# A change to a kernel

A Trainium2 kernel in raw Bass. Each change is traced through the code before it is run; then its result is given, and at the end why.

## The inputs

From the reference program:

~~~python
D_MODEL = 1024
BATCH = 1
SEQ = 512
DEPTH = 2
N_MIXERS = 2
EPS = 1e-6
BLOCK = 128
SWA_HEADS = 16
SWA_KV_HEADS = 2
SWA_HEAD_DIM = 64
WINDOW = 128
SWA_GROUP = SWA_HEADS // SWA_KV_HEADS
SWA_QKV_DIM = (SWA_HEADS + 2 * SWA_KV_HEADS) * SWA_HEAD_DIM
DIFF_HEADS = 8
DIFF_HEAD_DIM = 64
DIFF_QKV_DIM = 3 * DIFF_HEADS * 2 * DIFF_HEAD_DIM
D_FF = 2816
CONV_WIDTH = 3
N_A_LAYERS = (DEPTH + 1) // 2
N_B_LAYERS = DEPTH // 2
kernel_name = "hybrid_swa_sink_diffattn_alibi_convffn"
_drawn_inputs = setup_inputs
def setup_inputs(seed: int = 0) -> dict:
    key = jax.random.key(seed)
    ks = jax.random.split(key, 24)
    f32 = jnp.float32
    def nrm(k, shape, scale):
        return jax.random.normal(k, shape, f32) * scale
    def gain(k, shape):
        return 1.0 + 0.02 * jax.random.normal(k, shape, f32)
    return {
        "x": jax.random.normal(ks[0], (BATCH, SEQ, D_MODEL), f32),
        "mix_pre_g": gain(ks[1], (DEPTH, D_MODEL)),
        "mix_post_g": gain(ks[2], (DEPTH, D_MODEL)),
        "ffn_pre_g": gain(ks[3], (DEPTH, D_MODEL)),
        "ffn_post_g": gain(ks[4], (DEPTH, D_MODEL)),
        "swa_w_qkv": nrm(ks[5], (N_A_LAYERS, D_MODEL, SWA_QKV_DIM), D_MODEL ** -0.5),
        "swa_sinks": nrm(ks[6], (N_A_LAYERS, SWA_HEADS), 1.0),
        "swa_w_o": nrm(ks[7], (N_A_LAYERS, SWA_HEADS * SWA_HEAD_DIM, D_MODEL),
                        (SWA_HEADS * SWA_HEAD_DIM) ** -0.5),
        "diff_w_qkv": nrm(ks[8], (N_B_LAYERS, D_MODEL, DIFF_QKV_DIM), D_MODEL ** -0.5),
        "diff_lam_q1": nrm(ks[9], (N_B_LAYERS, DIFF_HEAD_DIM), 0.1),
        "diff_lam_k1": nrm(ks[10], (N_B_LAYERS, DIFF_HEAD_DIM), 0.1),
        "diff_lam_q2": nrm(ks[11], (N_B_LAYERS, DIFF_HEAD_DIM), 0.1),
        "diff_lam_k2": nrm(ks[12], (N_B_LAYERS, DIFF_HEAD_DIM), 0.1),
        "diff_subln_g": gain(ks[13], (N_B_LAYERS, 2 * DIFF_HEAD_DIM)),
        "diff_w_o": nrm(ks[14], (N_B_LAYERS, DIFF_HEADS * 2 * DIFF_HEAD_DIM, D_MODEL),
                         (DIFF_HEADS * 2 * DIFF_HEAD_DIM) ** -0.5),
        "ffn_w_up": nrm(ks[15], (DEPTH, D_MODEL, 2 * D_FF), D_MODEL ** -0.5),
        "ffn_conv_w": nrm(ks[16], (DEPTH, CONV_WIDTH, 2 * D_FF), CONV_WIDTH ** -0.5),
        "ffn_conv_b": nrm(ks[17], (DEPTH, 2 * D_FF), 0.01),
        "ffn_w_down": nrm(ks[18], (DEPTH, D_FF, D_MODEL), D_FF ** -0.5),
    }
def setup_inputs(seed=0):
    import zlib
    import numpy as np
    out = dict(_drawn_inputs(seed))
    spreads = {}
    factors = {'ffn_post_g': 3.284,
     'diff_lam_q1': 20.456,
     'diff_lam_k1': 49.253,
     'diff_subln_g': 40.024,
     'ffn_conv_b': 4.377,
     'diff_lam_q2': 8.0,
     'diff_lam_k2': 8.0}
    for name, (base, spread) in spreads.items():
        noise = np.random.default_rng([zlib.crc32(name.encode()), seed]).standard_normal(out[name].shape)
        drawn = base * np.exp(spread * noise) if base else spread * noise
        out[name] = __import__('jax').numpy.asarray(drawn.astype(out[name].dtype))
    for name, factor in factors.items():
        out[name] = (out[name] * factor).astype(out[name].dtype)
    return out
~~~

## The kernel

This version passes the check below. Parts that the changes do not touch are left out, as marked.

~~~python
import math
from contextlib import ExitStack
import concourse.bass as bass
from concourse import mybir
ALU = mybir.AluOpType
ACT = mybir.ActivationFunctionType
F32 = mybir.dt.float32
F32R = mybir.dt.float32r
P = 128
EPS = 1e-6
BANK = 512
HI, LO = 0, 1
# ... lines 13 to 15 left out
def build(nc, x, mix_pre_g, mix_post_g, ffn_pre_g, ffn_post_g, swa_w_qkv, swa_sinks, swa_w_o,
          diff_w_qkv, diff_lam_q1, diff_lam_k1, diff_lam_q2, diff_lam_k2, diff_subln_g, diff_w_o,
          ffn_w_up, ffn_conv_w, ffn_conv_b, ffn_w_down, out):
    _, S, D = x.shape
    KD = D // P
    TT = S // P
    DH = 64
    SWA_H = swa_sinks.shape[1]
    SWA_G = 2
    DIFF_H = D // (2 * DH)
# ... lines 26 to 28 left out
    STEPS = SWA_H // SWA_G
# ... lines 30 to 33 left out
    WIN = 128
    units = []
    def stage_units(n):
        first = len(units)
        units.extend([None] * n)
        return first
    U_QKV = [0, 0]
    U_WO, U_UP, U_DOWN = [0, 0], [0, 0], [0, 0]
    U_QKV[0] = stage_units(2 + STEPS)
    U_WO[0] = stage_units(KD)
    U_UP[0] = stage_units(2 * KF)
    U_DOWN[0] = stage_units(KF)
    U_V1 = stage_units(8)
    U_QKV[1] = stage_units(2 * DIFF_H)
    U_WO[1] = stage_units(KD)
    U_UP[1] = stage_units(2 * KF)
# ... lines 50 to 53 left out
    ring_units = [u for u in range(N_UNITS) if not held_aside(u)]
    ring_index = {u: n for n, u in enumerate(ring_units)}
    def used(u):
# ... lines 57 to 63 stand in the diff
        return 16 * sum(n_dmas(v) for v in range(u % RING, u + 1, RING))
    up_v = [ffn_w_up[i].rearrange("(k p) n -> p k n", p=P) for i in range(2)]
    down_v = [ffn_w_down[i].rearrange("(k p) n -> k p n", p=P) for i in range(2)]
# ... lines 67 to 71 left out
    out_v = out[0].rearrange("(m p) d -> m p d", p=P)
    with ExitStack() as ctx:
        top = [(nc.sbuf_base + 31) // 32 * 32]
        def place(name, cols, dt, at=None):
            off = top[0] if at is None else at
            t = nc.alloc_sbuf_tensor_at(name, [P, cols], dt, offset=off)
            if at is None:
                top[0] += cols * 4
# ... lines 80 to 102 left out
        v0_t, e = place("v0", S, F32, at=e)
# ... lines 104 to 120 left out
        hT = hT_t[:, :].rearrange("p (s k t) -> p s k t", s=2, k=KD)
# ... lines 122 to 124 left out
        xr = x_t[:, :].rearrange("p (m d) -> p m d", m=TT)
# ... lines 126 to 140 left out
        v1 = v1_t[:, :].rearrange("p (j d) -> p j d", j=TT)
# ... lines 142 to 162 left out
        r_y = small(TT)
# ... lines 164 to 178 left out
        ps_t = ctx.enter_context(nc.psum_tensor("ps", [P, 8 * BANK], F32))
        ps = ps_t[:, :].rearrange("p (b n) -> p b n", b=8)
        U_BANK, S_BANK, T_BANK, O_BANK = 0, 2, 5, 7
        NS, NT = 3, 2
        WARM_UP = 32
        ROWS_BANK = 3
        def sem(name):
            return ctx.enter_context(nc.semaphore(name))
        x_landed = [sem(f"x_landed{m}") for m in range(TT)]
        small_landed = sem("small_landed")
# ... lines 189 to 194 stand in the diff
        unit_used = sem("unit_used")
        const_made = sem("const_made")
        rows_turned = sem("rows_turned")
        conv_c_ready = sem("conv_c_ready")
# ... lines 199 to 205 left out
        x_new = sem("x_new")
# ... lines 207 to 212 left out
        h_lo = sem("h_lo")
        qk_out = sem("qk_out")
        qk_lo = sem("qk_lo")
        v_turned = sem("v_turned")
        v_out = sem("v_out")
        scores_ready = sem("scores_ready")
        scored = sem("scored")
# ... lines 220 to 244 left out
        NORMS = 5
        QK0 = [0, 2 + STEPS]
        def qk_lo_of(l, j):
            return max(j, 1) if l == 0 else 1 + STEPS + j + 1
        BLOCKS = [
# ... lines 250 to 252 left out
        S0 = [0, STEPS * len(BLOCKS[0])]
# ... lines 254 to 267 left out
        def score_cols(l, blocks, which):
            at = 0
# ... lines 270 to 272 left out
        def probs_of(l, m, n, a=0, b=None):
            b = keys_of(l, n)[1] if b is None else b
            if l == 0:
                return probs0[:, m, n, a * P:b * P]
            return probs1[:, m, CAUSAL_AT[n] + a * P:CAUSAL_AT[n] + b * P]
        def tiles_before(s):
            return TT * s
        def y_before(s):
            return TT * (s - 1)
# ... lines 282 to 286 left out
        def wait_product(eng, s, m):
            if m < TT - 1:
                eng.wait_ge(y_ready, (TT - 1) * (s - 1) + m + 1)
            else:
                last = U_WO if s % 2 else U_DOWN
                eng.wait_ge(unit_used, last[(s - 1) // 2] + (KD if s % 2 else KF))
        def tail_plan(s, next_unit):
            if s == 0:
                plan = "x0 x1 s0 h0 h1 x2 s1 x3 h2 s2 h3 s3"
            elif s == NORMS - 1:
                plan = "y0 n0 y1 n1 y2 n2 y3 n3"
            elif s % 2:
                plan = "y0 y1 n0 n1 x0 x1 h0 h1 y2 n2 s0 x2 s1 s2 h2 s3 y3 n3 x3 h3"
            else:
                plan = "y0 n0 x0 y1 n1 h0 x1 y2 n2 s0 h1 s1 x2 y3 n3 s2 s3 x3 h2 h3"
# ... lines 302 to 310 stand in the diff
        def y_banks(m):
            return ps_t[:, 2 * m * BANK:(2 * m + 2) * BANK]
        block = ctx.enter_context(nc.Block())
        @block.sync
        def _(sp):
            def free_raw(u):
                if u >= RING:
                    sp.wait_ge(w_lo, u - RING + 1)
            def load(u, dst, src):
                sp.dma_start(dst, src).then_inc(raw_landed[u % RING], 16)
            def whole(u, shape_k=KD):
                return raw[:, u % RING, :].rearrange("p (k n) -> p k n", k=shape_k)
            def load_gains(s):
                if s > 0:
                    sp.dma_start(gpost_t[:, :], post_gain(s).broadcast_to([P, D])).then_inc(gain_post_landed, 16)
                if s < NORMS - 1:
                    sp.dma_start(gpre_t[:, :], pre_gain(s).broadcast_to([P, D])).then_inc(gain_pre_landed, 16)
# ... lines 328 to 337 left out
            for m in range(TT):
                sp.dma_start(xr[:, m, :], x_v[m]).then_inc(x_landed[m], 16)
# ... lines 340 to 344 left out
            sp.dma_start(sinks, swa_sinks[0:1, :].broadcast_to([P, SWA_H])).then_inc(small_landed, 16)
            for a, v in enumerate((diff_lam_q1, diff_lam_k1, diff_lam_q2, diff_lam_k2)):
                sp.dma_start(lamv[:, a, :], v[0:1, :].broadcast_to([P, DH])).then_inc(small_landed, 16)
            sp.dma_start(subln, diff_subln_g.rearrange("a p -> p a")).then_inc(small_landed, 16)
# ... lines 349 to 360 left out
            for l in range(2):
# ... lines 362 to 376 left out
                sp.wait_ge(oT_lo, STEPS * (l + 1))
                sp.wait_ge(oT_hi, STEPS * (l + 1))
                load_gains(2 * l + 1)
                with sp.Fori(0, KF // 2) as it:
                    for j in range(4):
                        u = U_UP[l] + j
                        sp.wait_ge(w_lo, it * 4 + (u - RING + 1))
                        col = (j % 2) * FF + (j // 2) * P
                        sp.dma_start(whole(u), up_v[l][:, :, bass.ds(it * (2 * P) + col, P)]).then_inc(
                            raw_landed[u % RING], 16)
                for k in range(KF):
# ... lines 388 to 390 left out
                    if k == RING + 1:
                        sp.wait_ge(act_lo, KF * (l + 1))
# ... lines 393 to 401 stand in the diff
            def constant(ins):
                made[0] += 1
# ... lines 404 to 409 left out
            def rms_factor(sums_in, other, plus_eps, factor, ready, at, step, done, count):
                pool.wait_ge(ready, at)
                nc.gpsimd.tensor_scalar(plus_eps, sums_in, EPS, other, ALU.add, ALU.add).then_inc(step, 1)
# ... lines 413 to 435 left out
            for i in range(STEPS - 2):
                pool.wait_ge(scored, 8 * (i + 1))
                pool.wait_ge(alibi_made, 4 + max(i - 1, 0))
                t = alibi0[:, i % 2, :, :].rearrange("p g w -> p (g w)")
                nc.gpsimd.tensor_scalar(t, t, 0.5, 1.0, ALU.mult, ALU.mult).then_inc(alibi_made, 1)
# ... lines 441 to 443 left out
            pool.wait_ge(h_lo, tiles_before(3))
            pool.wait_ge(h_hi, tiles_before(3))
# ... lines 446 to 451 left out
            for h in range(DIFF_H):
                done = 8 * (STEPS + h + 1)
                if h + 1 < DIFF_H:
                    pool.wait_ge(scored, done)
                    pool.wait_ge(alibi_made, made1 + 1 + h)
                    nc.gpsimd.tensor_scalar(t, t, 0.5, 1.0, ALU.mult, ALU.mult).then_inc(alibi_made, 1)
                for n in range(TT):
                    pool.wait_ge(recip, STEPS + h + 1)
                    a = probs_of(1, 0, n)
                    nc.gpsimd.tensor_scalar(a, a, recips[:, n:n + 1], 1.0, ALU.mult, ALU.mult).then_inc(map1_scaled, 1)
# ... lines 462 to 477 left out
        def w_parts(u):
            if held_aside(u):
                return wo_aside[:, (u - U_WO[0 if u < U_V1 else 1]) % 4, :, :]
            return w_ring[:, ring_index[u] % RING, :, :]
        def free_w(eng, u):
            if not held_aside(u) and ring_index[u] >= RING:
                eng.wait_ge(unit_used, used(ring_units[ring_index[u] - RING]))
        @block.scalar
        def _(act):
            def split_hi(u):
                act.wait_ge(raw_landed[u % RING], landed(u))
                free_w(act, u)
                nc.scalar.activation(w_parts(u)[:, HI, :], raw[:, u % RING, :], ACT.Copy).then_inc(w_hi, 1)
            last_square = [None]
            def square(src, cols, total, done, count):
                if last_square[0]:
                    act.wait_ge(*last_square[0])
                nc.scalar.activation(junk_t[:, cols], src, ACT.Square, scale=D ** -0.5, accum_out=total).then_inc(done, 1)
                last_square[0] = (done, count)
            def branch_square(s, m):
                wait_product(act, s, m)
                for half in range(2):
                    square(ps[:, 2 * m + half, :], slice(half * BANK, (half + 1) * BANK),
                           ss_y[:, 2 * m + half:2 * m + half + 1], y_sq, 2 * (y_before(s) + m) + half + 1)
            def x_square(s, m):
                if s == 0:
                    act.wait_ge(x_landed[m], 16)
                else:
                    act.wait_ge(x_new, y_before(s) + m + 1)
                square(xr[:, m, :], slice(0, D), ss_x[:, m:m + 1], x_sq, tiles_before(s) + m + 1)
            def hT_hi(s, m):
                act.wait_ge(x_turned, tiles_before(s) + m + 1)
                nc.scalar.activation(hT[:, HI, :, m * P:(m + 1) * P],
                                     y_banks(m).rearrange("p (k t) -> p k t", k=KD), ACT.Copy).then_inc(h_hi, 1)
            def norm_tail(s, next_unit=None):
                act_does = {"y": branch_square, "x": x_square, "h": hT_hi}
                for what, n in tail_plan(s, next_unit):
                    if what == "s":
                        split_hi(n)
# ... lines 517 to 529 stand in the diff
                ins.then_inc(qk_out, 1)
            def exp_blocks(l, i, first=0, last=8):
                order = [b for bank in BLOCKS[l] for b in bank]
                for e, (m, n) in list(enumerate(order))[first:last]:
                    act.wait_ge(scored, 8 * (STEPS * l + i) + e + 1)
                    if e == 0 and l + i > 0:
                        act.wait_ge(recip, STEPS * l + i)
                    a = probs_of(l, m, n)
# ... lines 538 to 540 left out
            def oT_hi_part(l, i):
                act.wait_ge(o_turned, STEPS * l + i + 1)
                if l == 0:
                    ins = nc.scalar.activation(oT[:, HI, i, :], ps[:, O_BANK, :], ACT.Copy)
                else:
                    ins = nc.scalar.activation(oT[:, HI, i, :], ps[:, O_BANK, :], ACT.Identity, bias=0.0, scale=sub_gain)
                ins.then_inc(oT_hi, 1)
            def probsT_out(l, i, groups):
                dst = probsT0 if l == 0 else probsT1
                for g in groups:
                    n = T0[l] + NGRP[l] * i + g
                    act.wait_ge(t_ready, n + 1)
                    b = min(4 * g + 4, len(TURNS[l]))
                    nc.scalar.activation(dst[:, 4 * g:b, :].rearrange("p b q -> p (b q)"),
# ... lines 555 to 563 stand in the diff
            nc.scalar.activation(lam_exps, lam_sums, ACT.Exp).then_inc(lam_exp, 1)
            for i in range(STEPS):
                exp_blocks(0, i)
# ... lines 567 to 572 left out
                split_steps(split_hi, MID[0][i])
# ... lines 574 to 576 left out
                if i + 1 < STEPS:
                    q_hi_out(0, 3 + i)
# ... lines 579 to 581 left out
            def ffn(l):
                def unit_step(it, j, first):
                    c, val = j // 2, j % 2
                    act.wait_ge(unit_used, it * 4 + (U_UP[l] + j + 1))
# ... lines 586 to 596 left out
                def hi_part(it, c, chunk_off):
                    act.wait_ge(gated, it * 2 + (KF * l + chunk_off + 1))
                    nc.scalar.activation(actT[:, HI, bass.ds(it * 2 + chunk_off, 1), :].rearrange("p a t -> p (a t)"),
                                         prod[:, c, :], ACT.Copy).then_inc(act_hi, 1)
                def split_ahead(it, j):
                    u = U_UP[l] + j
                    act.wait_ge(raw_landed[u % RING], it * 16 + landed(u + RING))
                    act.wait_ge(unit_used, it * 4 + (u + 1))
                    nc.scalar.activation(w_parts(u)[:, HI, :], raw[:, u % RING, :], ACT.Copy).then_inc(w_hi, 1)
                def pair(it, first):
                    for j in range(4):
                        unit_step(it, j, first)
                        if j % 2 == 0 and not (first and j == 0):
# ... lines 610 to 613 left out
                pair(0, True)
                with act.Fori(1, KF // 2) as it:
                    pair(it, False)
                hi_part(KF // 2 - 1, 1, 1)
                for u in range(U_DOWN[l], U_DOWN[l] + KF - RING):
                    split_hi(u + RING)
# ... lines 620 to 637 stand in the diff
                    act.wait_ge(o_norm_step, 5 * h)
                for n in range(TT):
                    a = on1_t[:, n * P:(n + 1) * P]
                    nc.scalar.activation(a, a, ACT.Square, scale=1.0 / 16, accum_out=ss_o[:, n:n + 1]).then_inc(o_sq, 1)
            for h in range(DIFF_H):
# ... lines 643 to 645 left out
                if h + 1 < DIFF_H:
                    k_hi_out(1, 2 * h + 2)
                split_steps(split_hi, MID[1][h])
# ... lines 649 to 651 left out
                if h + 1 < DIFF_H:
                    q_hi_out(1, 2 * h + 3)
# ... lines 654 to 661 left out
        def _(dve):
            def split_lo(u):
                dve.wait_ge(w_hi, u + 1)
                p = w_parts(u)
                nc.vector.tensor_tensor(p[:, LO, :], raw[:, u % RING, :], p[:, HI, :].bitcast(F32),
                                        ALU.subtract).then_inc(w_lo, 1)
            def branch_gain(s, m):
                if m == 0:
                    dve.wait_ge(gain_post_landed, 16 * s)
                for half in range(2):
                    dve.wait_ge(y_sq, 2 * (y_before(s) + m) + half + 1)
                    y = ps[:, 2 * m + half, :]
                    nc.vector.tensor_tensor(y, y, gpost_t[:, half * BANK:(half + 1) * BANK],
                                            ALU.mult).then_inc(y_gained, 1)
            def update_x(s, m):
# ... lines 677 to 682 stand in the diff
                n = tiles_before(s) + m + 1
                if m == 0:
                    dve.wait_ge(gain_pre_landed, 16 * (s + 1))
                if s == 0:
                    dve.wait_ge(x_landed[m], 16)
                else:
                    dve.wait_ge(x_new, y_before(s) + m + 1)
# ... lines 690 to 692 left out
                nc.vector.scalar_tensor_tensor(out=xs[:, m % 2, :], in0=xr[:, m, :], scalar=r_x[:, m:m + 1],
                                               in1=gpre_t[:, :], op0=ALU.mult, op1=ALU.mult).then_inc(x_scaled, 1)
            def hT_lo(s, m):
                dve.wait_ge(h_hi, tiles_before(s) + m + 1)
                cols = slice(m * P, (m + 1) * P)
                nc.vector.tensor_tensor(hT[:, LO, :, cols], y_banks(m).rearrange("p (k t) -> p k t", k=KD),
                                        hT[:, HI, :, cols].bitcast(F32), ALU.subtract).then_inc(h_lo, 1)
            def norm_tail(s, next_unit=None):
                dve_does = {"y": branch_gain, "n": update_x, "x": scale_x, "h": hT_lo}
                for what, n in tail_plan(s, next_unit):
                    if what == "s":
                        split_lo(n)
# ... lines 705 to 711 stand in the diff
                                                  qs[l][HALF[m], m, :].bitcast(F32), ALU.subtract)
                ins.then_inc(qk_lo, 1)
            def k_lo_part(l, j):
                dve.wait_ge(qk_out, QK0[l] + j + 1)
                for m in range(2):
                    ins = nc.vector.tensor_tensor(k_lo[l][HALF[m], :], ps[HALF[m], U_BANK + j % 2, :],
                                                  k_hi[l][HALF[m], m, :].bitcast(F32), ALU.subtract)
                ins.then_inc(qk_lo, 1)
            def bias_scores(l, i):
                e = 0
                for b, blocks in enumerate(BLOCKS[l]):
                    n_bank = S0[l] + i * len(BLOCKS[l]) + b
                    dve.wait_ge(scores_ready, n_bank + 1)
                    for w, (m, n) in enumerate(blocks):
# ... lines 726 to 731 left out
                        lo, hi = score_cols(l, blocks, w)
                        if l == 0:
                            head = m * STEPS + i
                            table = alibi0[:, i % 2, m, 2 * WIN - (hi - lo):2 * WIN]
                            least = neg_sinks[:, head:head + 1]
                        else:
# ... lines 738 to 744 stand in the diff
            def oT_lo_part(l, i):
                dve.wait_ge(oT_hi, STEPS * l + i + 1)
                hi = oT[:, HI, i, :].bitcast(F32)
                if l == 0:
                    ins = nc.vector.tensor_tensor(oT[:, LO, i, :], ps[:, O_BANK, :], hi, ALU.subtract)
                else:
                    ins = nc.vector.scalar_tensor_tensor(out=oT[:, LO, i, :], in0=ps[:, O_BANK, :], scalar=sub_gain,
                                                         in1=hi, op0=ALU.mult, op1=ALU.subtract)
# ... lines 753 to 759 left out
            for a in range(2):
                lam_op(nc.vector.tensor_tensor_reduce(lamv[:, 2 * a, :], lamv[:, 2 * a, :], lamv[:, 2 * a + 1, :],
                                                      1.0, 0.0, ALU.mult, ALU.add, lam_sums[:, a:a + 1]))
            lam_op(nc.vector.tensor_scalar(sub_gain, subln, 1.0 - LAMBDA_INIT, None, ALU.mult))
            lam_op(nc.vector.tensor_scalar(neg_sinks, sinks, -1.0, None, ALU.mult))
            dve.wait_ge(rows_turned, 1)
            nc.vector.tensor_copy(conv_c.rearrange("p l w c -> p (l w c)"),
# ... lines 767 to 774 stand in the diff
            lam_op(nc.vector.tensor_scalar(neg_lam, lam_diff, -LAMBDA_INIT, None, ALU.add))
            dve.wait_ge(lam_step, 6)
            def output0(i):
# ... lines 778 to 781 left out
                nc.vector.tensor_tensor(
                    on0_t[:, :].rearrange("p (n g d) -> p n g d", n=TT, g=SWA_G),
                    ps[:, O_BANK, :].rearrange("p (n g d) -> p n g d", n=TT, g=SWA_G),
                    recips.rearrange("p (g n) -> p n g", g=SWA_G).unsqueeze(3).broadcast_to([P, TT, SWA_G, DH]),
                    ALU.mult).then_inc(o_ready, 1)
            for i in range(STEPS):
# ... lines 788 to 793 stand in the diff
                dve.wait_ge(sink_exp, 2 * (i + 1))
                if i:
                    dve.wait_ge(recip, i)
                nc.vector.tensor_tensor(denom, sums, sink_exps, ALU.add).then_inc(denoms, 1)
# ... lines 798 to 803 left out
                split_steps(split_lo, ahead[1:] + MID[0][i])
# ... lines 805 to 808 left out
            def ffn(l):
                def taps(it, j):
# ... lines 811 to 813 left out
                    for t, s_ in ((1, conv_mid), (0, conv_done)):
# ... lines 815 to 818 left out
                        nc.vector.scalar_tensor_tensor(
                            out=conv[:, c, val, back:S], in0=ps[:, j, 0:S - back],
                            scalar=wt[:, bass.ds(it * 2 + col, 1)],
                            in1=conv[:, c, val, back:S], op0=ALU.mult, op1=ALU.add).then_inc(s_, 1)
                def gate(it, c, first):
# ... lines 824 to 827 left out
                    nc.vector.tensor_tensor(prod[:, c, :], conv[:, c, 0, :], conv[:, c, 1, :], ALU.mult).then_inc(gated, 1)
# ... lines 829 to 834 left out
                def split_ahead(it, j):
# ... lines 836 to 838 left out
                    nc.vector.tensor_tensor(p[:, LO, :], raw[:, u % RING, :], p[:, HI, :].bitcast(F32),
                                            ALU.subtract).then_inc(w_lo, 1)
                def pair(it, first):
                    for j in range(4):
                        taps(it, j)
                        if j % 2 == 0 and not (first and j == 0):
                            lo_part(it, 1 - j // 2, j // 2 - 1)
                        if j % 2 == 1:
                            gate(it, j // 2, first)
                        split_ahead(it, j)
                if l == 0:
                    dve.wait_ge(conv_c_ready, 1)
                pair(0, True)
                with dve.Fori(1, KF // 2) as it:
                    pair(it, False)
                lo_part(KF // 2 - 1, 1, 1)
                for u in range(U_DOWN[l], U_DOWN[l] + KF - RING):
                    split_lo(u + RING)
# ... lines 857 to 863 stand in the diff
            def clamp(h):
                dve.wait_ge(pv_done, STEPS + h + 1)
                if h:
                    dve.wait_ge(o_sq, 4 * h)
                nc.vector.tensor_scalar(on1_t[:, :], ps[:, O_BANK, :], 1.9e19, -1.9e19, ALU.min, ALU.max).then_inc(o_clamped, 1)
            def output1(h):
# ... lines 870 to 872 left out
                nc.vector.tensor_tensor(
                    on1_t[:, :].rearrange("p (n d) -> p n d", n=TT), ps[:, O_BANK, :].rearrange("p (n d) -> p n d", n=TT),
                    r_o.unsqueeze(2).broadcast_to([P, TT, P]), ALU.mult).then_inc(o_ready, 1)
            for h in range(DIFF_H):
                if h:
                    clamp(h - 1)
# ... lines 879 to 884 stand in the diff
                nc.vector.reciprocal(recips, sums).then_inc(recip, 1)
                dve.wait_ge(recip, STEPS + h + 1)
                nc.vector.tensor_scalar(lam_recips, recips[:, TT:2 * TT], neg_lam, None, ALU.mult).then_inc(lam_recip, 1)
                dve.wait_ge(lam_recip, h + 1)
                for n in range(TT):
                    dve.wait_ge(map1_scaled, 4 * h + n + 1)
# ... lines 891 to 899 stand in the diff
                if h + 1 < DIFF_H:
                    q_lo_part(1, 2 * h + 3)
            clamp(DIFF_H - 1)
            output1(DIFF_H - 1)
            oT_lo_part(1, DIFF_H - 1)
            norm_tail(3, U_UP[1])
# ... lines 906 to 908 left out
        def _(pe):
            def three_passes(dst, w_of, a_of, first, last, weights_stay):
                for n, (ws, as_) in enumerate(((HI, HI), (HI, LO), (LO, HI))):
                    stay, move = (w_of(ws), a_of(as_)) if weights_stay else (a_of(ws), w_of(as_))
                    mm = nc.tensor.matmul(dst, stay, move, start=first and n == 0, stop=last and n == 2)
                return mm
            def turn_x(s, m):
                pe.wait_ge(x_scaled, tiles_before(s) + m + 1)
# ... lines 917 to 928 stand in the diff
                            mm = three_passes(ps[:, banks[c], t], lambda w: p[:, w, k * P:(k + 1) * P],
                                              lambda a: hT[:, a, k, t], k == 0, k == KD - 1, True)
                        if half:
                            mm.then_inc(unit_used, 1)
                        elif c in turns:
                            turns[c]()
            def unit_product(u, bank, between={}):
                p = w_parts(u)
                for k in range(KD):
                    if k in between:
                        between[k]()
                    mm = three_passes(ps[:, bank, :], lambda s, k=k: p[:, s, k * P:(k + 1) * P],
                                      lambda s, k=k: hT[:, s, k, :], k == 0, k == KD - 1, True)
                mm.then_inc(unit_used, 1)
            def qk_unit(l, j, between={}):
# ... lines 944 to 954 stand in the diff
                banks = BLOCKS[l][2 * pair:2 * pair + 2]
                for w in range(len(banks[0])):
                    for last in (False, True):
                        for b, blocks in enumerate(banks):
                            m, n = blocks[w]
# ... lines 960 to 966 stand in the diff
                                mm.then_inc(scores_ready, 1)
            def turn_probs(l, i, groups):
                for g in groups:
# ... lines 970 to 972 left out
                    for b, (m, n, j) in enumerate(TURNS[l][4 * g:4 * g + 4]):
# ... lines 974 to 978 left out
                        mm = nc.tensor.transpose(ps[:, T_BANK + n_grp % NT, b * P:(b + 1) * P],
                                                 probs_of(l, m, n, a, a + 1), ident)
                    mm.then_inc(t_ready, 1)
            def probs_v(l, i, tiles=range(TT)):
# ... lines 983 to 985 left out
                for n in tiles:
                    for m in range(SWA_G if l == 0 else 1):
                        j0, nj = keys_of(l, n)
                        for j in range(j0, j0 + nj):
# ... lines 990 to 997 left out
                            mm = nc.tensor.matmul(dst, lhs, rhs, start=j == j0, stop=j == j0 + nj - 1)
                if tiles[-1] == TT - 1:
                    mm.then_inc(pv_done, 1)
            def turn_o(l, i):
                pe.wait_ge(o_ready, STEPS * l + i + 1)
                src = on0_t if l == 0 else on1_t
                for n in range(TT):
                    mm = nc.tensor.transpose(ps[:, O_BANK, n * P:(n + 1) * P], src[:, n * P:(n + 1) * P], ident)
                mm.then_inc(o_turned, 1)
            def token_rows(m, k, u, acts, first, last, release):
                p = w_parts(u)
                for half in range(2):
                    mm = three_passes(ps[:, 2 * m + half, :], lambda s: p[:, s, half * BANK:(half + 1) * BANK],
                                      lambda s: acts[:, s, k, m * P:(m + 1) * P], first, last, False)
                if release:
                    mm.then_inc(unit_used, 1)
                if last and not release:
                    mm.then_inc(y_ready, 1)
            def w_o_chunk(l, m, k):
                pe.wait_ge(w_lo, U_WO[l] + k + 1)
                pe.wait_ge(oT_lo, STEPS * l + k + 1)
                ends = (0, KD - 1) if m < TT - 1 else (4, 3)
                token_rows(m, k, U_WO[l] + k, oT, k == ends[0], k == ends[1], m == TT - 1)
            def last_step_and_w_o(l):
                last = STEPS - 1
                pe.wait_ge(qk_lo, qk_lo_of(l, 9 if l == 0 else 15))
                def chunks(m, ks):
                    for k in ks:
                        w_o_chunk(l, m, k)
                done = len(BLOCKS[l]) // 2 - 1
                for pair in range(1, done + 1):
                    chunks(0, (pair - 1,))
# ... lines 1030 to 1045 stand in the diff
                chunks(1, (last,))
                s = 2 * l + 1
                chunks(2, range(1, KD - 1))
                turn_x(s, 0)
                chunks(2, (KD - 1,))
                turn_x(s, 1)
                chunks(3, (4, 5, 6, 7, 0, 1))
                turn_x(s, 2)
# ... lines 1054 to 1060 stand in the diff
                        pe.wait_ge(conv_done, it * 4 + (2 * KF * l + j - 3))
                        unit_product(U_UP[l] + j, j)
                def down_chunk(k, tiles, release):
                    pe.wait_ge(w_lo, U_DOWN[l] + k + 1)
                    pe.wait_ge(act_lo, KF * l + k + 1)
                    for m in tiles:
                        token_rows(m, k, U_DOWN[l] + k, actT, k == 0, k == KF - 1, release and m == tiles[-1])
# ... lines 1068 to 1074 left out
                for m in range(TT):
                    for n, k in enumerate(range(KF - RING, KF)):
                        down_chunk(k, (m,), m == TT - 1)
                        if l == 0 and n == 1 and m >= 2:
                            turn_x(2, m - 2)
            pe.wait_ge(const_made, 3)
            for _ in range(WARM_UP):
                nc.tensor.transpose(ps[:, O_BANK, 0:P], ident, ident)
            turn_x(0, 0)
            turn_x(0, 1)
            def turn_rows():
                pe.wait_ge(small_landed, 16 * 10)
                for i in range(2):
                    for w in range(TAPS + 1):
# ... lines 1089 to 1103 stand in the diff
                if i:
# ... lines 1105 to 1136 stand in the diff
                between = {3: lambda: turn_probs(1, h, (0,)), 5: lambda: turn_probs(1, h, (1,))}
                if h:
                    between[1] = lambda: turn_o(1, h - 1)
                qk_unit(1, 2 * h + 3, between)
                turn_probs(1, h, (2,))
                probs_v(1, h)
                scores(1, h + 1, 0)
# ... lines 1144 to 1163 left out
~~~

## The check

Each version is built for the chip and then run in the instruction-level simulator with its race detector on. The run must end, and the outputs must be finite and agree with the reference within bounds. A version can fail by a data race, a semaphore race, a deadlock, NaN or inf, wrong values, a read of memory that it has not written, or a refusal by the build. The simulator fills memory that was never written with NaN and refuses most reads of bytes that still belong to an earlier tile.

## Change 1, to the kernel above

~~~diff
--- before.py
+++ after.py
@@ -57,7 +57,8 @@
         for b in U_WO:
             if b <= u < b + KD:
                 return b + (u - b - 4) % KD + 1
-        return u + 1
+        turn = {U_QKV[0] + 1: 3, U_QKV[0] + 2: 2, U_V1 + 7: U_V1 + 10, U_QKV[1]: U_V1 + 8, U_QKV[1] + 1: U_V1 + 9}
+        return turn.get(u, u + 1)
     def n_dmas(u):
         return 2 if U_QKV[0] + 2 <= u < U_WO[0] + KD else 1
     def landed(u):
@@ -189,6 +190,7 @@
         gain_post_landed = sem("gain_post_landed")
         gain_pre_landed = sem("gain_pre_landed")
         raw_landed = [sem(f"raw_landed{r}") for r in range(RING)]
+        out_ready = sem("out_ready")
         out_stored = sem("out_stored")
         w_hi = sem("w_hi")
         w_lo = sem("w_lo")
@@ -302,9 +304,9 @@
             return [(what, int(m) + (next_unit if what == "s" else 0)) for what, m in map(tuple, plan.split())]
         q1 = U_QKV[1]
         MID = [[[], [], [], [10], [12], [14], [16], []],
-               [[q1 + c for c in cs] for cs in ([6], [8], [10], [12], [14], [17], [20, 21], [])]]
+               [[q1 + c for c in cs] for cs in ([6], [8], [10], [12], [14], [17], [19, 20], [])]]
         END = [[[7], [8], [9], [11], [13], [15], [17], []],
-               [[q1 + c for c in cs] for cs in ([7], [9], [11], [13], [15, 16], [18, 19], [22, 23], [])]]
+               [[q1 + c for c in cs] for cs in ([7], [9], [11], [13], [15, 16], [18], [21, 22, 23], [])]]
         def split_steps(split, of):
             for u in of:
                 split(u)
@@ -393,9 +395,11 @@
                         sp.wait_ge(act_hi, KF * (l + 1))
                         load_gains(2 * l + 2)
             for m in range(TT):
-                sp.wait_ge(x_new, y_before(NORMS - 1) + m + 1)
-                sp.dma_start(out_v[m], xr[:, m, :]).then_inc(out_stored, 16)
-            sp.wait_ge(out_stored, 16 * TT)
+                for half in range(2):
+                    sp.wait_ge(out_ready, 2 * m + half + 1)
+                    cols = slice(half * BANK, (half + 1) * BANK)
+                    sp.dma_start(out_v[m][:, cols], xr[:, m, cols]).then_inc(out_stored, 16)
+            sp.wait_ge(out_stored, 16 * 2 * TT)
         @block.gpsimd
         def _(pool):
             made = [0]
@@ -517,13 +521,13 @@
                     elif what in act_does:
                         act_does[what](s, n)
             def q_hi_out(l, j, bank=None):
-                act.wait_ge(unit_used, U_QKV[l] + j + 1)
+                act.wait_ge(unit_used, used(U_QKV[l] + j))
                 bank = U_BANK + j % 2 if bank is None else bank
                 for m in range(2):
                     ins = nc.scalar.activation(qs[l][HALF[m], m, :], ps[HALF[m], bank, :], ACT.Copy)
                 ins.then_inc(qk_out, 1)
             def k_hi_out(l, j):
-                act.wait_ge(unit_used, U_QKV[l] + j + 1)
+                act.wait_ge(unit_used, used(U_QKV[l] + j))
                 for to in range(2):
                     for m in range(2):
                         ins = nc.scalar.activation(k_hi[l][HALF[m ^ to], m, :], ps[HALF[m], U_BANK + j % 2, :], ACT.Copy)
@@ -555,9 +559,9 @@
                                          ps[:, T_BANK + n % NT, 0:(b - 4 * g) * P], ACT.Copy).then_inc(t_taken, 1)
             norm_tail(0, 0)
             k_hi_out(0, 0)
-            act.wait_ge(unit_used, U_QKV[0] + 2)
+            q_hi_out(0, 2, bank=2)
+            act.wait_ge(unit_used, used(U_QKV[0] + 1))
             nc.scalar.activation(vT0_t[:, :], ps[:, U_BANK + 1, :], ACT.Copy).then_inc(qk_out, 1)
-            q_hi_out(0, 2, bank=2)
             for u in (4, 5, 6):
                 split_hi(u)
             act.wait_ge(lam_step, 2)
@@ -620,18 +624,20 @@
             norm_tail(1, U_UP[0])
             ffn(0)
             norm_tail(2, U_V1)
-            for c in range(8):
+            def v_copies(half):
+                act.wait_ge(unit_used, used(U_V1 + 4 * half + 3))
+                for m in range(TT):
+                    nc.scalar.activation(v1[:, m, half * BANK:(half + 1) * BANK], ps[:, 4 * half + m, :],
+                                         ACT.Copy).then_inc(v_out, 1)
+            for c in range(7):
                 split_hi(U_V1 + c + 4)
-                if c % 4 == 3:
-                    act.wait_ge(unit_used, U_V1 + c + 1)
-                    for m in range(TT):
-                        nc.scalar.activation(v1[:, m, (c // 4) * BANK:(c // 4 + 1) * BANK],
-                                             ps[:, c // 4 * 4 + m, :], ACT.Copy).then_inc(v_out, 1)
-            uq = U_QKV[1]
+                if c == 3:
+                    v_copies(0)
             k_hi_out(1, 0)
             q_hi_out(1, 1)
-            split_hi(uq + 4)
-            split_hi(uq + 5)
+            v_copies(1)
+            for c in range(3, 6):
+                split_hi(q1 + c)
             def o_squares(h):
                 act.wait_ge(o_clamped, h + 1)
                 if h:
@@ -677,6 +683,12 @@
                 n = y_before(s) + m + 1
                 dve.wait_ge(y_gained, 2 * n)
                 dve.wait_ge(y_rs, n)
+                if s == NORMS - 1:
+                    for half in range(2):
+                        x_half = xr[:, m, half * BANK:(half + 1) * BANK]
+                        nc.vector.scalar_tensor_tensor(out=x_half, in0=ps[:, 2 * m + half, :], scalar=r_y[:, m:m + 1],
+                                                       in1=x_half, op0=ALU.mult, op1=ALU.add).then_inc(out_ready, 1)
+                    return
                 nc.vector.scalar_tensor_tensor(out=xr[:, m, :], in0=y_banks(m), scalar=r_y[:, m:m + 1],
                                                in1=xr[:, m, :], op0=ALU.mult, op1=ALU.add).then_inc(x_new, 1)
             def scale_x(s, m):
@@ -705,7 +717,7 @@
                     else:
                         dve_does[what](s, n)
             def q_lo_part(l, j, bank=None):
-                dve.wait_ge(qk_out, QK0[l] + j + 1)
+                dve.wait_ge(qk_out, QK0[l] + j + 1 - (l == 0 and j == 2))
                 bank = U_BANK + j % 2 if bank is None else bank
                 for m in range(2):
                     ins = nc.vector.tensor_tensor(qs[l][HALF[1 - m], m, :], ps[HALF[m], bank, :],
@@ -738,7 +750,7 @@
                             table = bias1_t[:, S - (hi - lo):S]
                             least = 3e38
                         c = m * TT + n
-                        nc.vector.tensor_tensor_reduce(probs_of(l, m, n), ps[:, S_BANK + n_bank % NS, lo:hi], table,
+                        nc.vector.tensor_tensor_reduce(probs_of(l, m, n), ps[:, S_BANK + (n_bank - S0[l]) % NS, lo:hi], table,
                                                        -SCALE, least, ALU.add, ALU.min,
                                                        neg_max[:, c:c + 1]).then_inc(scored, 1)
                         e += 1
@@ -767,8 +779,6 @@
                                   ps[:, ROWS_BANK, 0:2 * (TAPS + 1) * 2 * KF]).then_inc(conv_c_ready, 1)
             k_lo_part(0, 0)
             q_lo_part(0, 2, bank=2)
-            dve.wait_ge(v_turned, 1)
-            nc.vector.tensor_copy(v0_t[:, :], ps[:, O_BANK, :]).then_inc(v_out, 1)
             dve.wait_ge(lam_exp, 1)
             lam_op(nc.vector.tensor_tensor(lam_diff, lam_exps[:, 1:2], lam_exps[:, 0:1], ALU.subtract))
             dve.wait_ge(lam_step, 5)
@@ -788,6 +798,9 @@
                 if i:
                     output0(i - 1)
                 bias_scores(0, i)
+                if i == 0:
+                    dve.wait_ge(v_turned, 1)
+                    nc.vector.tensor_copy(v0_t[:, :], ps[:, O_BANK, :]).then_inc(v_out, 1)
                 ahead = END[0][i - 1] if i else [4, 5, 6]
                 split_lo(ahead[0])
                 dve.wait_ge(exps, 8 * (i + 1))
@@ -857,7 +870,7 @@
             norm_tail(1, U_UP[0])
             ffn(0)
             norm_tail(2, U_V1)
-            for c in range(8):
+            for c in range(7):
                 split_lo(U_V1 + c + 4)
             k_lo_part(1, 0)
             q_lo_part(1, 1)
@@ -879,6 +892,9 @@
                 bias_scores(1, h)
                 if h:
                     output1(h - 1)
+                ahead = END[1][h - 1] if h else [q1 + 3, q1 + 4, q1 + 5]
+                if h + 1 == DIFF_H:
+                    split_lo(ahead[0])
                 dve.wait_ge(exps, 8 * (STEPS + h + 1))
                 if h:
                     dve.wait_ge(mixed, 4 * h)
@@ -891,9 +907,12 @@
                     a = probs_of(1, 0, n)
                     nc.vector.scalar_tensor_tensor(out=a, in0=probs_of(1, 1, n), scalar=lam_recips[:, n:n + 1],
                                                    in1=a, op0=ALU.mult, op1=ALU.add).then_inc(mixed, 1)
-                split_steps(split_lo, END[1][h - 1] if h else [q1 + 4, q1 + 5])
+                if h + 1 < DIFF_H:
+                    split_steps(split_lo, ahead)
                 if h:
                     oT_lo_part(1, h - 1)
+                if h + 1 == DIFF_H:
+                    split_steps(split_lo, ahead[1:])
                 if h + 1 < DIFF_H:
                     k_lo_part(1, 2 * h + 2)
                 split_steps(split_lo, MID[1][h])
@@ -917,12 +936,12 @@
                 for k in range(KD):
                     mm = nc.tensor.transpose(y_banks(m)[:, k * P:(k + 1) * P], xs[:, m % 2, k * P:(k + 1) * P], ident)
                 mm.then_inc(x_turned, 1)
-            def first_units(s, first, n, banks, turns):
+            def first_units(s, order, banks, turns):
                 half_cols = S // 2
                 for half in range(2):
                     pe.wait_ge(h_lo, tiles_before(s) + 2 * half + 2)
-                    for c in range(n):
-                        u, p = first + c, w_parts(first + c)
+                    for c, u in enumerate(order):
+                        p = w_parts(u)
                         pe.wait_ge(w_lo, u + 1)
                         t = slice(half * half_cols, (half + 1) * half_cols)
                         for k in range(KD):
@@ -944,11 +963,13 @@
                 u = U_QKV[l] + j
                 pe.wait_ge(w_lo, u + 1)
                 if j >= 2:
-                    pe.wait_ge(qk_out, QK0[l] + j - 1)
+                    pe.wait_ge(qk_out, QK0[l] + j - 1 + (l == 0))
                     pe.wait_ge(qk_lo, qk_lo_of(l, j - 2))
                 unit_product(u, U_BANK + j % 2, between)
             def scores(l, i, pair):
                 pe.wait_ge(qk_lo, qk_lo_of(l, 2 + i if l == 0 else 2 * i + 1))
+                if l == 1 and i == 0 and pair == 1:
+                    pe.wait_ge(v_out, 1 + 8)
                 at = S0[l] + i * len(BLOCKS[l]) + 2 * pair
                 if at >= S0[l] + NS - 1:
                     pe.wait_ge(scored, blocks_through(at + 1 - NS + 1))
@@ -960,7 +981,7 @@
                             lo, hi = score_cols(l, blocks, w)
                             rows, k = (HALF[m], k_lo[l]) if last else (slice(0, P), k_hi[l][:, m, :])
                             j = keys_of(l, n)[0] * P
-                            mm = nc.tensor.matmul(ps[:, S_BANK + (at + b) % NS, lo:hi],
+                            mm = nc.tensor.matmul(ps[:, S_BANK + (at - S0[l] + b) % NS, lo:hi],
                                                   qs[l][rows, m, n * P:(n + 1) * P],
                                                   k[rows, j:j + hi - lo], start=not last, stop=last)
                             if last and w == len(blocks) - 1:
@@ -1030,16 +1051,19 @@
                     scores(l, last, pair)
                 chunks(0, range(done, 4))
                 turn_o(l, last - 1)
-                chunks(0, range(4, last - 1))
+                chunks(0, (4,))
+                pe.wait_ge(scored, 8 * STEPS * (l + 1))
+                chunks(1, (0,))
                 turn_probs(l, last, (0, 1))
-                chunks(0, (last - 1,))
-                pe.wait_ge(scored, 8 * STEPS * (l + 1))
+                chunks(1, (1,))
                 turn_probs(l, last, range(2, NGRP[l]))
-                chunks(1, (0,))
+                chunks(1, (2,))
                 probs_v(l, last)
-                chunks(1, range(1, 3 if l == 0 else last - 1))
+                chunks(1, range(3, 4 if l == 0 else 6))
                 turn_o(l, last)
-                chunks(1, range(3 if l == 0 else last - 1, last))
+                chunks(1, range(4 if l == 0 else 6, 6))
+                chunks(0, (5, 6))
+                chunks(1, (6,))
                 pe.wait_ge(t_taken, T0[l] + NGRP[l] * STEPS)
                 chunks(2, (0,))
                 chunks(0, (last,))
@@ -1054,7 +1078,7 @@
                 chunks(3, (2, 3))
             def ffn(l):
                 s = 2 * l + 1
-                first_units(s, U_UP[l], 4, [0, 1, 2, 3], {2: lambda: turn_x(s, 3)})
+                first_units(s, [U_UP[l] + c for c in range(4)], [0, 1, 2, 3], {2: lambda: turn_x(s, 3)})
                 with pe.Fori(1, KF // 2) as it:
                     for j in range(4):
                         pe.wait_ge(w_lo, it * 4 + (U_UP[l] + j + 1))
@@ -1089,15 +1113,14 @@
                         c = (i * (TAPS + 1) + w) * 2 * KF
                         mm = nc.tensor.transpose(ps[:, ROWS_BANK, c:c + 2 * KF], conv_rows[:, i, w, :], ident[0:2 * KF, 0:2 * KF])
                 mm.then_inc(rows_turned, 1)
-            first_units(0, 0, 3, [0, 1, 2], {0: lambda: turn_x(0, 2), 1: lambda: turn_x(0, 3), 2: turn_rows})
-            pe.wait_ge(qk_out, 2)
+            first_units(0, [0, 2, 1], [0, 2, 1], {0: lambda: turn_x(0, 2), 1: lambda: turn_x(0, 3), 2: turn_rows})
+            pe.wait_ge(conv_c_ready, 1)
+            scores(0, 0, 0)
+            pe.wait_ge(qk_out, 3)
             pe.wait_ge(h_lo, TT)
             for j in range(TT):
                 mm = nc.tensor.transpose(ps[:, O_BANK, j * P:(j + 1) * P], vT0_t[:, j * P:(j + 1) * P], ident)
             mm.then_inc(v_turned, 1)
-            pe.wait_ge(conv_c_ready, 1)
-            scores(0, 0, 0)
-            pe.wait_ge(v_out, 1)
             for i in range(STEPS - 1):
                 between = {2: lambda: scores(0, i, 1), 5: lambda: turn_probs(0, i, (0,)),
                            7: lambda: turn_probs(0, i, (1,))}
@@ -1105,32 +1128,38 @@
                     between[3] = lambda: turn_o(0, i - 1)
                 qk_unit(0, 3 + i, between)
                 turn_probs(0, i, (2,))
+                if i == 0:
+                    pe.wait_ge(v_out, 1)
                 probs_v(0, i, (0, 1))
                 turn_probs(0, i, (3,))
                 probs_v(0, i, (2, 3))
                 scores(0, i + 1, 0)
             last_step_and_w_o(0)
             ffn(0)
-            for half in range(2):
-                for tiles in (((0, 1), (2, 3)) if half == 0 else ((0, 1, 2, 3),)):
-                    for c in range(4):
-                        u = U_V1 + 4 * half + c
-                        pe.wait_ge(w_lo, u + 1)
-                        p = w_parts(u)
-                        for m in tiles:
-                            pe.wait_ge(h_lo, tiles_before(2) + m + 1)
-                            for kk in range(2):
-                                k = 2 * c + kk
-                                mm = three_passes(ps[:, 4 * half + m, :], lambda w: p[:, w, kk * BANK:(kk + 1) * BANK],
-                                                  lambda a: hT[:, a, k, m * P:(m + 1) * P], k == 0, k == KD - 1, False)
-                        if tiles[-1] == TT - 1:
-                            mm.then_inc(unit_used, 1)
-                        elif c in (0, 2):
-                            turn_x(2, 2 + c // 2)
+            def v_unit(c, tiles, release):
+                u, half = U_V1 + c, c // 4
+                pe.wait_ge(w_lo, u + 1)
+                p = w_parts(u)
+                for m in tiles:
+                    pe.wait_ge(h_lo, tiles_before(2) + m + 1)
+                    for kk in range(2):
+                        k = 2 * (c % 4) + kk
+                        mm = three_passes(ps[:, 4 * half + m, :], lambda w: p[:, w, kk * BANK:(kk + 1) * BANK],
+                                          lambda a: hT[:, a, k, m * P:(m + 1) * P], k == 0, k == KD - 1, False)
+                if release:
+                    mm.then_inc(unit_used, 1)
+            for c in range(4):
+                v_unit(c, (0, 1), False)
+                if c in (0, 2):
+                    turn_x(2, 2 + c // 2)
+            for c in range(4):
+                v_unit(c, (2, 3), True)
+            for c in range(4, 7):
+                v_unit(c, range(TT), True)
             pe.wait_ge(v_out, 1 + 4)
             qk_unit(1, 0)
             qk_unit(1, 1)
-            pe.wait_ge(v_out, 1 + 8)
+            v_unit(7, range(TT), True)
             scores(1, 0, 0)
             for h in range(DIFF_H - 1):
                 qk_unit(1, 2 * h + 2, {2: lambda: scores(1, h, 1), 4: lambda: scores(1, h, 2)})
~~~

### Trace

1. Hunks, in order.
- `used` gets a table `turn` of consumption ranks for five units.
- New semaphore `out_ready`.
- MID/END of layer 1: units 19 to 23 regrouped.
- Output stores: two per tile, on `out_ready`.
- `q_hi_out`/`k_hi_out` wait through `used`.
- ACT: `q_hi_out(0, 2)` now precedes the vT0 copy.
- ACT: `v_copies`; seven splits, then `k_hi_out`, `q_hi_out`, `v_copies(1)`, then splits q1+3 to q1+5.
- DVE `update_x`: last norm by halves.
- `q_lo_part` threshold; S bank index relative to `S0[l]`.
- DVE: v0 copy moves after `bias_scores(0, 0)`.
- DVE: seven splits; `ahead` in the head loop, split around `oT_lo_part` at h=7.
- PE: `first_units` takes an order; `qk_unit` threshold; `scores` waits v_out 9; w_o chunks reordered; the layer-0 start; `v_unit` with unit 7 after two qk units.

2. Do the ranks match the PE order? Layer 0 runs `[0, 2, 1]` and increments in the second half only, so unit 0 gives 1, unit 2 gives 2, unit 1 gives 3. The table has 1→3 and 2→2. Layer 1 releases V0 to V3 in the (2,3) pass (U_V1+1 to +4), V4 to V6 (+5 to +7), qk 0 (+8), qk 1 (+9), V7 (+10). The table says the same. TensorE matmuls complete in program order by the Trainium skill's TensorE page, so a count identifies its units.

3. Layer-0 start: can unit 2 in second place starve? PE after unit 0's first half issues `turn_x(0, 2)`, then needs w_lo ≥ 3, before `turn_x(0, 3)`. The plan is "x0 x1 s0 h0 h1 x2 s1 x3 h2 s2 h3 s3". s2 lies behind h2, which needs tile 2's turn, already issued; x3 needs no turn of tile 3. h3 lies after s2. So no cycle. Unit 2 goes to bank 2 and unit 1 to bank 1; both were tile 0 or 1 turn banks, released by h_lo ≥ 2.

4. qk_out order becomes k=1, q2=2, vT0=3, q3=4. `q_lo_part(0, 2)` waits 2+1-1 = 2. `q_lo_part(0, 3)` waits 4. `qk_unit(0, 3)` overwrites bank 1, last read by the vT0 copy; it waits 3-1+1 = 3, right. For j=4 the wait is 4, the copy of unit 3, stricter than needed. Could that block? `scores(0, 1, 0)`, issued just before, already needs qk_lo 3, which implies qk_out 4. No new dependency.

5. `scores(0, 0, 0)` ahead of the v turn writes banks 2 and 3. Bank 2 held unit 2; `qk_lo` ≥ 2 covers both its readers, since `q_lo_part` follows ACT's copy. Bank 3 held the rows; `conv_c_ready` is awaited. The v turns need qk_out 3 and h_lo 4, and write bank 7.

6. v0 copy after `bias_scores(0, 0)`: that needs pair 1, issued at k=2 of `qk_unit(0, 3)`. The v turns are issued before it. PE reaches `wait_ge(v_out, 1)` only before `probs_v(0, 0, ...)`, after pair 1. Nothing writes bank 7 in between, as `turn_o` begins at i=1. So v0 is written before its first read, and bank 7 is read before it is overwritten.

7. Layer-1 start. ACT splits U_V1+4 to q1+2, needing V0 to V6 used, all released before qk 0. `v_copies(0)` at c=3 waits U_V1+4 and yields v_out 5, which frees banks 0 to 3. PE's `qk_unit(1, 0)` and `(1, 1)` use banks 0 and 1. V7 continues the open groups in banks 4 to 7; a start flag clears only its own bank (PSUM page), so those partial sums survive. `v_unit(7)` needs w_lo U_V1+8, provided by c=3.

8. `scores(1, 0, 0)` no longer waits v_out 9. With `at - S0[1]` = 0 the banks are 2 and 3, free at v_out 5. Under the old index, 32 % 3 = 2 would give banks 4 and 2; the reindexing is therefore needed, and DVE uses `(n_bank - S0[l]) % NS` too. Pair 1 gives banks 4 and 2, and waits v_out 9 = 1+8. The T banks 5 and 6 and bank 7 are first written after pair 1 in PE order. `v_copies(1)` sits behind `q_hi_out(1, 1)` and waits U_V1+10, which PE reaches without ACT's later work.

9. q1+3: DVE splits it late in h=0, after `mixed`. Does that chain need `qk_unit(1, 3)`? `bias_scores(1, 0)` needs pairs 0, 1, 2, issued by the k=4 hook of `qk_unit(1, 2)`; its unit q1+2 is split at c=6. exps, recip, map1_scaled and mixed need no turn. ACT's split of q1+3 needs V7 used, satisfied before. q1+4 and q1+5 need U_V1+8 and +9. Their raw slots are freed by splits up to q1+1. No cycle.

10. Split order of layer 1: 6, 7, 8, ..., 17 | 18 | 19, 20 | 21, 22, 23 is ascending, so the counts w_hi ≥ u+1 hold. DVE at h=7 does 21 early, then 22 and 23 after `oT_lo_part(1, 6)`. `held_aside` is left out; units 20 to 23 would follow units 12 to 15, all issued by h=6. ACT's split of 23 also needs raw freed by DVE's split of 19, in MID of h=6.

11. Last step. m=0 takes chunks 0 to 4, then 5, 6, then 7; m=1 takes 0, 1, 2, 3 (or 3 to 5), the rest through 5, then 6, then 7. Each is complete, with k=0 first and 7 last. m=1 writes banks 2 and 3 only after `scored` ≥ 8*STEPS*(l+1), moved before `chunks(1, (0,))`. That DVE work needs only pairs already issued. For l=1, chunk 5 of m=1 precedes `turn_o(1, 7)` and needs w_lo through 21, split ahead of DVE's exps wait, and oT 5, done at h=6. Chunk 6 needs 22 and oT 6, after `turn_o(last - 1)`. DVE reaches both before `output1(7)`. The release m=3 is untouched, so `used` for U_WO still holds.

12. Stores: out_ready after half 0 of tile m is 2m+1, matching `2 * m + half + 1`. One engine increments, in FIFO order. The store of one half touches other columns than DVE's next write. One PSUM input per instruction, legal. Total 16*2*4 = 128, matching eight stores. x_new no longer rises at s=4; the printed waiters there were the stores alone, since plan s=4 has only y and n.

13. Names: `uq` is gone and its printed uses with it; `q1` is set beside MID, in scope for ACT and DVE. Lines 643 to 651 and 983 to 985 are unseen.

14. Nothing found fails. The riskiest new access is layer 1's early scores beside unread V banks, closed by the relative bank index and `pe.wait_ge(v_out, 1 + 8)` at pair 1. The forecast is a pass, with the unseen ACT ordering as the residual risk.

Verdict before the run: it passes the check (chance of passing: 87 in 100).

### Result

The version passed the check.

## Why change 1 passed

A near version failed with a data race:

~~~text
PsumBankConflict: PSUM bank conflict (core 0): Activation READ(ps) and the earlier PE WRITE(ps) both use PSUM bank 4, partitions 0-31, and nothing orders them: the earlier instruction is PE instruction #2953 and engine Activation is only synchronized with PE instructions through #2948.
Prior Instruction I-6166 :  PE Matmult out=[dt.float32@ps_set+2176:[[4096, 128], [1, 256]]] in=[dt.float32r@k_hi_twice1_75_set:[[1024, 128], [1, 256]], dt.float32r@q_parts1_77_set+128:[[1024, 128], [1, 128]]] start_tensor_calc=True stop_tensor_calc=False tile_size=(128, 128) tile_position=(0, 0) 
[cut]
~~~

From that version to this one:

~~~diff
--- before.py
+++ after.py
@@ -751,5 +751,5 @@
                             least = 3e38
                         c = m * TT + n
-                        nc.vector.tensor_tensor_reduce(probs_of(l, m, n), ps[:, S_BANK + n_bank % NS, lo:hi], table,
+                        nc.vector.tensor_tensor_reduce(probs_of(l, m, n), ps[:, S_BANK + (n_bank - S0[l]) % NS, lo:hi], table,
                                                        -SCALE, least, ALU.add, ALU.min,
                                                        neg_max[:, c:c + 1]).then_inc(scored, 1)
@@ -969,4 +969,6 @@
             def scores(l, i, pair):
                 pe.wait_ge(qk_lo, qk_lo_of(l, 2 + i if l == 0 else 2 * i + 1))
+                if l == 1 and i == 0 and pair == 1:
+                    pe.wait_ge(v_out, 1 + 8)
                 at = S0[l] + i * len(BLOCKS[l]) + 2 * pair
                 if at >= S0[l] + NS - 1:
@@ -980,5 +982,5 @@
                             rows, k = (HALF[m], k_lo[l]) if last else (slice(0, P), k_hi[l][:, m, :])
                             j = keys_of(l, n)[0] * P
-                            mm = nc.tensor.matmul(ps[:, S_BANK + (at + b) % NS, lo:hi],
+                            mm = nc.tensor.matmul(ps[:, S_BANK + (at - S0[l] + b) % NS, lo:hi],
                                                   qs[l][rows, m, n * P:(n + 1) * P],
                                                   k[rows, j:j + hi - lo], start=not last, stop=last)
@@ -1161,6 +1163,4 @@
             scores(1, 0, 0)
             for h in range(DIFF_H - 1):
-                if h == 0:
-                    pe.wait_ge(v_out, 1 + 8)
                 qk_unit(1, 2 * h + 2, {2: lambda: scores(1, h, 1), 4: lambda: scores(1, h, 2)})
                 between = {3: lambda: turn_probs(1, h, (0,)), 5: lambda: turn_probs(1, h, (1,))}
~~~

The place most likely to break is the start of layer 1. `scores(1, 0, 0)` is now issued while banks 4 to 7 still hold V sums that `v_copies(1)` has yet to read, and the old `pe.wait_ge(v_out, 1 + 8)` before it is gone.

Two lines on PE keep it right, together with DVE's matching index `(n_bank - S0[l]) % NS`. With `(at - S0[l] + b) % NS`, pair 0 gives indices 0 and 1, which are banks 2 and 3; these are free since `pe.wait_ge(v_out, 1 + 4)`. Pair 1 gives 2 % 3 = 2 and 3 % 3 = 0, banks 4 and 2, and waits for v_out 9 first.

The near version kept `(at + b) % NS`. S0[1] is 8 * 4 = 32, with the 4 taken from the two score pairs per layer-0 step, so pair 0 fell on 32 % 3 = 2 and 33 % 3 = 0: banks 4 and 2. Its v_out wait stood after `scores(1, 0, 0)`.

The message agrees. The PE write at `ps_set+2176` is 4 * 512 + 128, bank 4, with `k_hi_twice1` as an operand. The Activation read is likely `v_copies(1)` at m = 0, ordered only through PE #2948, not #2953.

The rule, that two engines may not touch one PSUM bank and quadrant unordered, comes from the PSUM page and the message. On a chip the scores could also overwrite V sums before the copy (not run).

The trace in hindsight. The forecast was right. Step 8 decided it: it computed banks 4 and 2 for the old index, banks 2 and 3 for the new one, and placed the v_out 9 wait at pair 1. The near version's message confirms that arithmetic. Step 13 only overstates the unseen lines, since lines 646 to 648 are printed. The value S0[1] = 32 rests on the left-out `BLOCKS`; bank 4 in the message fits it. Step 10 leaned on the left-out `held_aside`, and step 13 left some lines unseen. The pass settles for the simulator that the unseen ACT order neither deadlocks nor races; it settles nothing about the chip.

To carry over. When a wait that guards PSUM banks is moved past an earlier consumer, compute the bank numbers of every access that now runs before it, including the rotating index's value at the start of that phase.
